# A change to a kernel

A Trainium2 kernel in Tile. Each change is traced through the code before it is run; then its result is given, and at the end why.

## The inputs

From the reference program:

~~~python
D_MODEL = 2048
BATCH = 1
SEQ = 256
DEPTH = 2
CHUNK = 64
Q_BLOCK = 128
N_A_LAYERS = DEPTH // 2
N_B_LAYERS = DEPTH - N_A_LAYERS
EPS = 1e-6
GLA_HEADS = 4
GLA_QK_DIM = D_MODEL // 2
GLA_V_DIM = D_MODEL
GLA_DK = GLA_QK_DIM // GLA_HEADS
GLA_DV = GLA_V_DIM // GLA_HEADS
GLA_GATE_RANK = 16
GLA_GATE_TAU = 16.0
GLA_IN_DIM = 2 * GLA_QK_DIM + 2 * GLA_V_DIM + GLA_GATE_RANK
SB_HEADS = 16
SB_HEAD_DIM = D_MODEL // SB_HEADS
SB_KV_HEADS = 4
SB_GROUP = SB_HEADS // SB_KV_HEADS
SB_KV_DIM = SB_KV_HEADS * SB_HEAD_DIM
D_FF = 4 * D_MODEL
kernel_name = "yoco_gla_stickbreaking_hybrid"
_first_inputs = setup_inputs
_narrow_inputs = setup_inputs
_drawn_inputs = setup_inputs
def setup_inputs(seed: int = 0) -> dict:
    key = jax.random.key(seed)
    ks = jax.random.split(key, 16)
    def nrm(k, shape, fan_in):
        return jax.random.normal(k, shape, jnp.float32) * (fan_in ** -0.5)
    def gain(k, shape):
        return 1.0 + 0.01 * jax.random.normal(k, shape, jnp.float32)
    return {
        "x": jax.random.normal(ks[0], (BATCH, SEQ, D_MODEL), jnp.float32),
        "norm1_g": gain(ks[1], (DEPTH, D_MODEL)),
        "norm2_g": gain(ks[2], (DEPTH, D_MODEL)),
        "gla_w_in": nrm(ks[3], (N_A_LAYERS, D_MODEL, GLA_IN_DIM), D_MODEL),
        "gla_w_gate_up": nrm(ks[4], (N_A_LAYERS, GLA_GATE_RANK, GLA_QK_DIM), GLA_GATE_RANK),
        "gla_b_gate": 0.1 * jax.random.normal(ks[5], (N_A_LAYERS, GLA_QK_DIM), jnp.float32),
        "gla_head_g": gain(ks[6], (N_A_LAYERS, GLA_DV)),
        "gla_w_out": nrm(ks[7], (N_A_LAYERS, GLA_V_DIM, D_MODEL), GLA_V_DIM),
        "kv_norm_g": gain(ks[8], (D_MODEL,)),
        "kv_w": nrm(ks[9], (D_MODEL, 2 * SB_KV_DIM), D_MODEL),
        "sb_w_q": nrm(ks[10], (N_B_LAYERS, D_MODEL, SB_HEADS * SB_HEAD_DIM), D_MODEL),
        "sb_w_out": nrm(ks[11], (N_B_LAYERS, SB_HEADS * SB_HEAD_DIM, D_MODEL), SB_HEADS * SB_HEAD_DIM),
        "mlp_w_up": nrm(ks[12], (DEPTH, D_MODEL, D_FF), D_MODEL),
        "mlp_w_down": nrm(ks[13], (DEPTH, D_FF, D_MODEL), D_FF),
        "final_g": gain(ks[14], (D_MODEL,)),
    }
def setup_inputs(seed=0):
    import zlib
    import numpy as np
    out = dict(_first_inputs(seed))
    spreads = {}
    factors = {'norm1_g': 4.491, 'norm2_g': 5.073, 'gla_head_g': 8.0, 'kv_norm_g': 8.0, 'final_g': 5.561}
    for name, (base, spread) in spreads.items():
        noise = np.random.default_rng([zlib.crc32(name.encode()), seed]).standard_normal(out[name].shape)
        drawn = base * np.exp(spread * noise) if base else spread * noise
        out[name] = __import__('jax').numpy.asarray(drawn.astype(out[name].dtype))
    for name, factor in factors.items():
        out[name] = (out[name] * factor).astype(out[name].dtype)
    return out
def setup_inputs(seed=0):
    out = dict(_narrow_inputs(seed))
    wider = {'norm2_g': 4.46, 'gla_head_g': 4.25, 'kv_norm_g': 9.81, 'final_g': 6.28}
    for name, times in wider.items():
        mean = out[name].mean()
        out[name] = (mean + times * (out[name] - mean)).astype(out[name].dtype)
    return out
def setup_inputs(seed=0):
    import zlib
    import numpy as np
    out = dict(_drawn_inputs(seed))
    spreads = {}
    factors = {}
    for name, (base, spread) in spreads.items():
        noise = np.random.default_rng([zlib.crc32(name.encode()), seed]).standard_normal(out[name].shape)
        drawn = base * np.exp(spread * noise) if base else spread * noise
        out[name] = __import__('jax').numpy.asarray(drawn.astype(out[name].dtype))
    for name, factor in factors.items():
        out[name] = (out[name] * factor).astype(out[name].dtype)
    return out
~~~

## The kernel

This version passes the check below. Lines that stand in the diff are not repeated here, as marked.

~~~python
import math
from contextlib import ExitStack
import concourse.bass as bass
import concourse.tile as tile
from concourse import mybir
# ... lines 6 to 12 stand in the diff
P = 128
D = 2048
KT = D // P
T = 256
NT = T // P
FF = 8192
NQ = FF // D
CH = 512
NCH = D // CH
EPS = 1e-6
GLA_H = 4
DK = 256
DV = 512
TAU = 16.0
LEVELS = (64, 32, 16, 8, 4, 2, 1)
KVH = 4
GRP = 4
HD = 128
@with_exitstack
# ... lines 32 to 37 stand in the diff
    wsp = ctx.enter_context(tc.tile_pool(name="wsp", bufs=3))
    tmp = ctx.enter_context(tc.tile_pool(name="tmp", bufs=12))
    half = ctx.enter_context(tc.tile_pool(name="half", bufs=4))
    stat = ctx.enter_context(tc.tile_pool(name="stat", bufs=3))
    psB = ctx.enter_context(tc.tile_pool(name="psB", bufs=2, space=bass.MemoryType.PSUM))
    psA = ctx.enter_context(tc.tile_pool(name="psA", bufs=4, space=bass.MemoryType.PSUM))
    psM = ctx.enter_context(tc.tile_pool(name="psM", bufs=2, space=bass.MemoryType.PSUM))
    def t512(name, dt=F32):
# ... lines 46 to 78 stand in the diff
            def low():
                PE.matmul(ps[:, 0:T], wl[:, o:o + P], act[:, kt, 0:T], start=False, stop=False)
            if first:
                high()
                low()
# ... lines 84 to 108 stand in the diff
        y = stat.tile([P, n], F32, tag=f"rs_y{n}", name="rs_y")
        z = stat.tile([P, n], F32, tag=f"rs_z{n}", name="rs_z")
        S.activation(y, u, AF.Ln)
        S.activation(y, y, AF.Exp, scale=-0.5)
        V.tensor_tensor(z, y, y, op=ALU.mult)
        V.tensor_tensor(z, z, u, op=ALU.mult)
        V.tensor_scalar(z, z, -0.5, 1.5, op0=ALU.mult, op1=ALU.add)
        V.tensor_tensor(out, y, z, op=ALU.mult)
# ... lines 117 to 169 stand in the diff
    def spread(col, out, scale):
        ps = psm("spread")
        for t in range(NT):
            dg = half.tile([P, P], F32, tag="dg", name="dg", bufs=2)
            V.tensor_scalar(dg, ident, col[:, t:t + 1], scale, op0=ALU.mult, op1=ALU.mult)
            PE.matmul(ps[:, t * P:(t + 1) * P], ones, dg, start=t == 0, stop=t == NT - 1,
                      skip_group_check=True)
        V.tensor_copy(out, ps[:, 0:T])
    def feed(c, targets):
        for j2 in range(2):
            ps = psm("tr")
            for j in range(2):
                f = c * 4 + j2 * 2 + j
                for t in range(NT):
                    PE.transpose(ps[:, j * T + t * P:j * T + (t + 1) * P], h[:, t, f * P:(f + 1) * P], ident)
            for j in range(2):
                f = c * 4 + j2 * 2 + j
                src = ps[:, j * T:(j + 1) * T]
                for act, gi in targets:
                    g = gains[:, gi, f:f + 1]
# ... lines 190 to 234 stand in the diff
        for f in range(2):
            ft = 2 * hd + f
            PE.matmul(psg[:, f * T:(f + 1) * T], wgate[:, ft * P:(ft + 1) * P], alow,
                      start=f == 0, stop=f == 1, skip_group_check=True)
        for f in range(2):
            ft = 2 * hd + f
# ... lines 241 to 313 stand in the diff
                PE.matmul(po, st[0], vv[0], start=True, stop=True)
            else:
                PE.matmul(po, sx, vv[0], start=True, stop=False)
                PE.matmul(po, st[1], vv[1], start=False, stop=True)
# ... lines 318 to 329 stand in the diff
                for t in range(NT):
                    c = (j2 * 2 + j) * P
                    PE.transpose(ps[:, j * T + t * P:j * T + (t + 1) * P], gs[t][:, c:c + P], ident)
            f = hd * 4 + j2 * 2
# ... lines 334 to 354 stand in the diff
                V.scalar_tensor_tensor(y, s, 0.0, s, op0=ALU.max, op1=ALU.mult)
# ... lines 356 to 371 stand in the diff
        r = stat.tile([P, NT], F32, tag="rstd", name=name)
        rstd_of(ssq, r)
        r2 = stat.tile([P, NT], F32, tag="rstd2", name=name + "2")
        V.tensor_tensor(r2, r, r, op=ALU.mult)
# ... lines 376 to 383 stand in the diff
        if c == 0:
# ... lines 385 to 455 stand in the diff
        if c == 0:
            fg = actp.tile([P, D], F32, tag="act", name="fg")
            nc.gpsimd.dma_start(fg, a["final_g"].partition_broadcast(P))
            holder["fg"] = fg
# ... lines 460 to 466 stand in the diff
            hc = h[:, t, c * CH:(c + 1) * CH]
            if t == 0:
                V.tensor_scalar(hc, hc, rstd[:, t:t + 1], None, op0=ALU.mult)
            else:
                S.activation(hc, hc, AF.Copy, scale=rstd[:, t:t + 1])
            nc.sync.dma_start(a["out"][t * P:(t + 1) * P, c * CH:(c + 1) * CH], hc)
def _stationary(w):
    import numpy as np
    k, f = w.shape
    return np.ascontiguousarray(
        w.reshape(k // P, P, f // P, P).transpose(2, 1, 0, 3).reshape(f // P, P, k)
    )
def _moving(w):
    import numpy as np
    k, f = w.shape
    return np.ascontiguousarray(
        w.reshape(k // 512, 4, P, f // CH, CH).transpose(3, 0, 2, 1, 4).reshape(f // CH, k // 512, P, 4 * CH)
    )
def _lay_out(i):
    import numpy as np
    r = {}
    x = np.ascontiguousarray(i["x"][0])
    r["x"] = x
    r["xT"] = np.ascontiguousarray(x.T.reshape(KT, P, T).transpose(1, 0, 2))
    w_in = i["gla_w_in"][0]
    r["w_q"] = _stationary(w_in[:, 0:1024])
# ... lines 493 to 499 stand in the diff
    r["w_out"] = _moving(i["gla_w_out"][0])
    r["w_sk"] = _stationary(i["kv_w"][:, 0:512])
    r["w_sv"] = _moving(i["kv_w"][:, 512:1024])
    r["w_sq"] = _stationary(i["sb_w_q"][0])
    r["w_so"] = _moving(i["sb_w_out"][0])
    for n in range(2):
        r[f"w_up{n}"] = _stationary(i["mlp_w_up"][n])
        r[f"w_down{n}"] = np.stack([_moving(i["mlp_w_down"][n][q * D:(q + 1) * D]) for q in range(NQ)])
    g = [i["norm1_g"][0], i["norm2_g"][0], i["kv_norm_g"], i["norm1_g"][1], i["norm2_g"][1]]
# ... lines 509 to 522 stand in the diff
    import concourse.bacc as bacc
    from concourse.bass_utils import run_bass_kernel_spmd
    nc = bacc.Bacc("TRN2", target_bir_lowering=False, num_devices=1)
    arrays, args = {}, {}
    for name, arr in _lay_out({k: np.asarray(v) for k, v in inputs.items()}).items():
        arrays[f"in_{name}"] = arr
        args[name] = nc.dram_tensor(f"in_{name}", arr.shape, mybir.dt.from_np(arr.dtype), kind="ExternalInput").ap()
    args["out"] = nc.dram_tensor("out_0", (T, D), F32, kind="ExternalOutput").ap()
    with tile.TileContext(nc) as tc:
        yoco_kernel(tc, args)
    r = run_bass_kernel_spmd(nc, [arrays], core_ids=[0])
    return r.results[0]["out_0"].reshape(1, T, D)
~~~

## The check

Each version is built for the chip and then run in the instruction-level simulator with its race detector on. The run must end, and the outputs must be finite and agree with the reference within bounds. A version can fail by a data race, a semaphore race, a deadlock, NaN or inf, wrong values, a read of memory that it has not written, or a refusal by the build. The simulator fills memory that was never written with NaN and refuses most reads of bytes that still belong to an earlier tile. Tile gives a tile its slot at its first write; tiles of one tag take their slots in the order in which the code first writes them, while other ready work may be reordered; a deadlock over slots is found when the kernel is built.

## Change 1, to the kernel above

~~~diff
--- before.py
+++ after.py
@@ -6,7 +6,7 @@
 from concourse._compat import with_exitstack
 F32 = mybir.dt.float32
 F32R = mybir.dt.float32r
-U8 = mybir.dt.uint8
+U32 = mybir.dt.uint32
 AF = mybir.ActivationFunctionType
 ALU = mybir.AluOpType
 AX = mybir.AxisListType
@@ -32,6 +32,7 @@
 def yoco_kernel(ctx: ExitStack, tc: tile.TileContext, a: dict):
     nc = tc.nc
     V, S, PE = nc.vector, nc.scalar, nc.tensor
+    S.preload_act_table_set("natural_log_exp_and_others")
     const = ctx.enter_context(tc.tile_pool(name="const", bufs=1))
     actp = ctx.enter_context(tc.tile_pool(name="actp", bufs=2))
     wraw = ctx.enter_context(tc.tile_pool(name="wraw", bufs=3))
@@ -46,33 +47,80 @@
         return tmp.tile([P, 512], dt, tag="t512", name=name)
     def t256(name):
         return half.tile([P, T], F32, tag="t256", name=name)
-    def psb(name):
-        return psB.tile([P, 512], F32, tag="psB", name=name)
-    def psa(name):
-        return psA.tile([P, 512], F32, tag="psA", name=name)
     def psm(name):
         return psM.tile([P, 512], F32, tag="psM", name=name)
     def act_tile(name, pool=None):
         return (pool or actp).tile([P, KT, 2 * T], F32R, tag="act", name=name)
-    def weight_unit(src):
-        raw = wraw.tile([P, 2048], F32, tag="raw", name="raw")
-        nc.sync.dma_start(raw, src)
-        out = []
-        for i in range(2):
-            part = raw[:, i * 1024:(i + 1) * 1024]
+    pending = []
+    def pump(n=1):
+        for _ in range(n):
+            while pending:
+                try:
+                    next(pending[0])
+                    break
+                except StopIteration:
+                    pending.pop(0)
+    def drain():
+        while pending:
+            pump()
+    def out_order(w):
+        return [w[c, i] for c in (0, 1) for i in range(3)] + [w[c, 3] for c in (0, 1)] + \
+            [w[c, i] for c in (2, 3) for i in range(4)]
+    def mlp_order(up, down):
+        r = []
+        for q in range(NQ):
+            r += [up[q * KT + f] for f in range(KT)]
+            r += [down[q, c, i] for c in range(NCH) for i in range(4)]
+        return r
+    plan = []
+    for hd in range(GLA_H):
+        plan += [a["w_q"][2 * hd], a["w_q"][2 * hd + 1], a["w_k"][2 * hd], a["w_k"][2 * hd + 1]]
+        if hd == 0:
+            plan.append(a["w_a"])
+        plan += [a["w_v"][hd, i] for i in range(4)] + [a["w_r"][hd, i] for i in range(4)]
+    plan += out_order(a["w_out"])
+    plan += mlp_order(a["w_up0"], a["w_down0"])
+    plan += [a["w_sk"][n] for n in range(KVH)] + [a["w_sv"][0, i] for i in range(4)]
+    plan += [a["w_sq"][f] for f in range(KT)]
+    plan += out_order(a["w_so"])
+    plan += mlp_order(a["w_up1"], a["w_down1"])
+    state = {"n": 0, "raw": None, "place": None}
+    ready = []
+    def prefetch():
+        i = state["n"]
+        if i == 2 * len(plan):
+            return
+        state["n"] += 1
+        if i % 2 == 0:
+            raw = wraw.tile([P, 2048], F32, tag="raw", name="raw")
+            if i < 4:
+                for j in range(2):
+                    nc.sync.dma_start(raw[:, j * 1024:(j + 1) * 1024], plan[i // 2][:, j * 1024:(j + 1) * 1024])
+            else:
+                nc.sync.dma_start(raw, plan[i // 2])
+            state["raw"] = raw
+        part = state["raw"][:, (i % 2) * 1024:(i % 2 + 1) * 1024]
+        if state["place"] is None:
             wh = wsp.tile([P, 1024], F32R, tag="wh", name="wh")
             wl = wsp.tile([P, 1024], F32R, tag="wl", name="wl")
-            S.copy(wh, part)
-            V.tensor_tensor(wl, part, wh.bitcast(F32), op=ALU.subtract)
-            out.append((wh, wl))
-        return out
-    def unit_t(src, act, name, width=P, halves=None):
-        ps = psb(name)
-        halves = weight_unit(src) if halves is None else halves
-        per = KT // len(halves)
+        else:
+            wh, wl = state["place"].pop(0)
+        S.copy(wh, part)
+        V.tensor_tensor(wl, part, wh.bitcast(F32), op=ALU.subtract)
+        ready.append((wh, wl))
+    def next_half():
+        while len(ready) < 3:
+            n = len(ready)
+            prefetch()
+            if len(ready) == n:
+                break
+        return ready.pop(0)
+    def unit_t(act, name):
+        ps = psB.tile([P, 512], F32, tag="psB", name=name)
         for kt in range(KT):
-            wh, wl = halves[kt // per]
-            o = (kt % per) * P
+            if kt % 8 == 0:
+                wh, wl = next_half()
+            o = (kt % 8) * P
             first, last = kt == 0, kt == KT - 1
             def high():
                 PE.matmul(ps, wh[:, o:o + P], act[:, kt, :], start=first, stop=last)
@@ -84,25 +132,34 @@
             else:
                 low()
                 high()
+            if kt % 8 == 7:
+                pump()
         return ps
     def joined(ps, out, rows=P):
         lo = t256("lo")
         S.copy(lo[0:rows], ps[0:rows, T:2 * T])
         V.tensor_tensor(out, ps[0:rows, 0:T], lo[0:rows], op=ALU.add)
-    def chunk_n(srcs, act, name):
-        pss = [psa(f"{name}{t}") for t in range(NT)]
-        for kg, src in enumerate(srcs):
-            parts = weight_unit(src)
-            for k4 in range(4):
-                kt = kg * 4 + k4
-                wh, wl = parts[k4 // 2]
-                o = (k4 % 2) * CH
-                for t in range(NT):
-                    xh = act[:, kt, t * P:(t + 1) * P]
-                    xl = act[:, kt, T + t * P:T + (t + 1) * P]
-                    PE.matmul(pss[t], xh, wh[:, o:o + CH], start=kt == 0, stop=False)
-                    PE.matmul(pss[t], xl, wh[:, o:o + CH], start=False, stop=False)
-                    PE.matmul(pss[t], xh, wl[:, o:o + CH], start=False, stop=kt == KT - 1)
+    def banks(name):
+        return [psA.tile([P, 512], F32, tag="psA", name=f"{name}{t}") for t in range(NT)]
+    def half_n(pss, act, kt0, part, tiles=range(NT)):
+        wh, wl = part
+        for k in range(2):
+            kt = kt0 + k
+            o = k * CH
+            for t in tiles:
+                xh = act[:, kt, t * P:(t + 1) * P]
+                xl = act[:, kt, T + t * P:T + (t + 1) * P]
+                PE.matmul(pss[t], xh, wh[:, o:o + CH], start=kt == 0, stop=False)
+                PE.matmul(pss[t], xl, wh[:, o:o + CH], start=False, stop=False)
+                PE.matmul(pss[t], xh, wl[:, o:o + CH], start=False, stop=kt == KT - 1)
+    def unit_n(pss, act, kg):
+        for i in range(2):
+            half_n(pss, act, 4 * kg + 2 * i, next_half())
+            pump()
+    def chunk_n(act, name):
+        pss = banks(name)
+        for kg in range(4):
+            unit_n(pss, act, kg)
         return pss
     def rsqrt(u, out):
         n = u.shape[1]
@@ -117,53 +174,59 @@
     ident = const.tile([P, P], F32, name="ident")
     ones = const.tile([P, P], F32, name="ones")
     upper = const.tile([P, P], F32, name="upper")
-    smask = const.tile([P, P], F32, name="smask")
+    sbias = const.tile([P, P], F32, name="sbias")
     gains = const.tile([P, 5, KT], F32, name="gains")
     bgate = const.tile([P, 8], F32, name="bgate")
     gla = ExitStack()
     glap = gla.enter_context(tc.tile_pool(name="glap", bufs=1))
-    long = gla.enter_context(tc.tile_pool(name="long", bufs=11))
-    lmask = glap.tile([P, 8 * P], U8, name="lmask")
+    lmask = glap.tile([P, len(LEVELS) * 64], F32, name="lmask")
     wgate = glap.tile([16, 1024], F32, name="wgate")
     headg = glap.tile([P, DV], F32, name="headg")
-    scanm = glap.tile([P, 2 * T], U8, name="scanm")
+    scanm = glap.tile([P, 2 * T], F32, name="scanm")
     alow = glap.tile([16, T], F32, name="alow")
-    def g512(name):
-        return long.tile([P, 512], F32, tag="g512", name=name)
+    def g512(kind, bufs, name):
+        return glap.tile([P, 512], F32, tag=kind, name=name, bufs=bufs)
     h = const.tile([P, NT, D], F32, name="h")
     G_N1A, G_N2A, G_KV, G_N1B, G_N2B = range(5)
-    nc.gpsimd.dma_start(gains, a["gains"])
+    nc.scalar.dma_start(gains, a["gains"])
     xg = act_tile("xg")
-    for i in range(2):
-        xr = wraw.tile([P, 8, T], F32, tag="raw", name="xr")
-        for j in range(2):
-            nc.scalar.dma_start(xr[:, 4 * j:4 * j + 4], a["xT"][:, 8 * i + 4 * j:8 * i + 4 * j + 4])
-        for k in range(8):
-            kt = 8 * i + k
-            g = gains[:, G_N1A, kt:kt + 1]
-            S.activation(xg[:, kt, 0:T], xr[:, k], AF.Copy, scale=g)
-            V.scalar_tensor_tensor(xg[:, kt, T:2 * T], xr[:, k], g, xg[:, kt, 0:T].bitcast(F32),
-                                   op0=ALU.mult, op1=ALU.subtract)
+    xr = actp.tile([P, KT, T], F32, tag="act", name="xr")
+    for j in range(4):
+        nc.scalar.dma_start(xr[:, 4 * j:4 * j + 4], a["xT"][:, 4 * j:4 * j + 4])
+    def split_in(kt):
+        g = gains[:, G_N1A, kt:kt + 1]
+        hi = xg[:, kt, 0:T]
+        if kt % 4 == 1:
+            V.tensor_scalar(hi, xr[:, kt], g, None, op0=ALU.mult)
+        elif kt % 4 == 3:
+            nc.gpsimd.tensor_scalar(hi, xr[:, kt], g, None, op0=ALU.mult)
+        else:
+            S.activation(hi, xr[:, kt], AF.Copy, scale=g)
+        V.scalar_tensor_tensor(xg[:, kt, T:2 * T], xr[:, kt], g, hi.bitcast(F32), op0=ALU.mult, op1=ALU.subtract)
+    prefetch()
+    for kt in range(8):
+        split_in(kt)
+    prefetch()
+    for kt in range(8, KT):
+        split_in(kt)
     for t in range(NT):
-        nc.gpsimd.dma_start(h[:, t], a["x"][t * P:(t + 1) * P])
+        nc.scalar.dma_start(h[:, t], a["x"][t * P:(t + 1) * P])
+    V.memset(ones, 1.0)
+    V.memset(scanm, 1.0)
+    V.memset(scanm.rearrange("p (a t) -> p a t", t=P)[:, :, 0:1], 0.0)
     nc.gpsimd.dma_start(ident, a["ident"])
-    nc.gpsimd.dma_start(ones, a["ones"])
     nc.gpsimd.dma_start(wgate, a["w_gate"])
     nc.gpsimd.dma_start(bgate, a["b_gate"])
-    mraw = wraw.tile([P, 12 * P], F32, tag="raw", name="mraw")
-    nc.gpsimd.dma_start(mraw[:, 0:8 * P], a["lmask"])
-    nc.gpsimd.dma_start(mraw[:, 8 * P:12 * P], a["scanm"])
-    nc.gpsimd.tensor_copy(lmask, mraw[:, 0:8 * P])
-    nc.gpsimd.tensor_copy(scanm, mraw[:, 8 * P:12 * P])
+    nc.gpsimd.dma_start(lmask, a["lmask"])
     nc.gpsimd.dma_start(headg, a["head_g"].partition_broadcast(P))
     nc.gpsimd.dma_start(upper, a["upper"])
-    nc.gpsimd.dma_start(smask, a["smask"])
-    def squares(ssq, c):
-        for t in range(NT):
+    nc.gpsimd.dma_start(sbias, a["sbias"])
+    def squares(ssq, c, tiles=range(NT)):
+        for t in tiles:
             junk = t512("junk")
             S.activation(junk, h[:, t, c * CH:(c + 1) * CH], AF.Square, accum_out=ssq[:, t, c:c + 1])
-    def rstd_of(ssq, out):
-        u = stat.tile([P, NT], F32, tag="u", name="u")
+    def rstd_of(ssq, out, n=NT):
+        u = stat.tile([P, n], F32, tag=f"u{n}", name="u")
         V.reduce_sum(u, ssq, axis=AX.X)
         V.tensor_scalar(u, u, 1.0 / D, EPS, op0=ALU.mult, op1=ALU.add)
         rsqrt(u, out)
@@ -190,45 +253,23 @@
                     S.activation(act[:, f, 0:T], src, AF.Copy, scale=g)
                     V.scalar_tensor_tensor(act[:, f, T:2 * T], src, g, act[:, f, 0:T].bitcast(F32),
                                            op0=ALU.mult, op1=ALU.subtract)
-    ssq0 = stat.tile([P, NT, NCH], F32, tag="ssq", name="ssq0")
-    for c in range(NCH):
-        squares(ssq0, c)
     rstd0 = stat.tile([P, NT], F32, tag="rstd", name="rstd0")
-    rstd_of(ssq0, rstd0)
+    nrstd0 = stat.tile([P, NT], F32, tag="nrstd", name="nrstd0")
     rq2 = stat.tile([P, NT], F32, tag="rq2", name="rq2")
-    V.tensor_tensor(rq2, rstd0, rstd0, op=ALU.mult)
-    nrstd0 = stat.tile([P, NT], F32, tag="nrstd", name="nrstd0")
-    V.tensor_scalar(nrstd0, rstd0, -1.0, None, op0=ALU.mult)
     rbc0 = const.tile([P, T], F32, tag="rbc", name="rbc0")
-    spread(rstd0, rbc0, 1.0)
+    def first_rstd():
+        ssq0 = stat.tile([P, NT, NCH], F32, tag="ssq", name="ssq0")
+        for c in range(NCH):
+            squares(ssq0, c)
+            yield
+        rstd_of(ssq0, rstd0)
+        V.tensor_tensor(rq2, rstd0, rstd0, op=ALU.mult)
+        V.tensor_scalar(nrstd0, rstd0, -1.0, None, op0=ALU.mult)
+        yield
+        spread(rstd0, rbc0, 1.0)
     oT = act_tile("oT")
-    for hd in range(GLA_H):
-        qT = g512("qT").rearrange("p (f t) -> p f t", f=2)
-        kT = g512("kT").rearrange("p (f t) -> p f t", f=2)
-        for dst, src in ((qT, a["w_q"]), (kT, a["w_k"])):
-            for f in range(2):
-                ps = unit_t(src[2 * hd + f], xg, "qk")
-                joined(ps, dst[:, f])
-        if hd == 0:
-            raw = wraw.tile([P, 256], F32, tag="raw", name="rawa")
-            nc.sync.dma_start(raw, a["w_a"])
-            halves = []
-            for i in range(2):
-                part = raw[:, i * 128:(i + 1) * 128].rearrange("p (k c) -> p k c", c=16)
-                wh = wsp.tile([P, 1024], F32R, tag="wh", name="wha")
-                wl = wsp.tile([P, 1024], F32R, tag="wl", name="wla")
-                nc.gpsimd.memset(wh.bitcast(F32), 0.0)
-                nc.gpsimd.memset(wl.bitcast(F32), 0.0)
-                whv = wh.rearrange("p (k c) -> p k c", c=P)[:, :, 0:16]
-                wlv = wl.rearrange("p (k c) -> p k c", c=P)[:, :, 0:16]
-                S.copy(whv, part)
-                V.tensor_tensor(wlv, part, whv.bitcast(F32), op=ALU.subtract)
-                halves.append((wh, wl))
-            ps = unit_t(None, xg, "alow", halves=halves)
-            araw = t256("araw")
-            joined(ps, araw[0:16], rows=16)
-            V.tensor_tensor(alow, araw[0:16], rbc0[0:16], op=ALU.mult)
-        cum = g512("cum")
+    def scores(hd, qT, kT, st, sx):
+        cum = g512("cum", 2, "cum")
         ab = t512("ab")
         mn = t512("mn")
         psg = psm("gate")
@@ -241,73 +282,66 @@
             sl = slice(f * T, (f + 1) * T)
             S.activation(ab[:, sl], psg[:, sl], AF.Abs, bias=bgate[:, ft:ft + 1])
             V.tensor_scalar(mn[:, sl], psg[:, sl], bgate[:, ft:ft + 1], 0.0, op0=ALU.add, op1=ALU.min)
+        yield
         S.activation(ab, ab, AF.Exp, scale=-1.0)
         S.activation(ab, ab, AF.Ln, bias=1.0)
         V.tensor_tensor(mn, mn, ab, op=ALU.subtract)
+        yield
         V.tensor_tensor_scan(cum, scanm, mn, 0.0, op0=ALU.mult, op1=ALU.add)
+        yield
         cumv = cum.rearrange("p (f t) -> p f t", f=2)
-        def gram(ps, col, lhs, rhs, first, last):
-            for f in range(2):
-                PE.matmul(ps[:, col * P:(col + 1) * P], lhs(f), rhs(f),
-                          start=first and f == 0, stop=last and f == 1, skip_group_check=True)
         e = t512("e0").rearrange("p (f t) -> p f t", f=2)
         V.tensor_tensor(e[:, :, 0:P], cumv[:, :, P - 1:P].broadcast_to([P, 2, P]), cumv[:, :, 0:P], op=ALU.subtract)
         V.tensor_copy(e[:, :, P:T], cumv[:, :, P:T])
         S.activation(e, e, AF.Exp, scale=1.0 / TAU)
         V.tensor_tensor(e[:, :, 0:P], e[:, :, 0:P], kT[:, :, 0:P], op=ALU.mult)
         V.tensor_tensor(e[:, :, P:T], e[:, :, P:T], qT[:, :, P:T], op=ALU.mult)
+        yield
         psx = psm("cross")
-        gram(psx, 0, lambda f: e[:, f, 0:P], lambda f: e[:, f, P:T], True, True)
-        sx = half.tile([P, P], F32, tag="sx", name="sx", bufs=2)
-        S.copy(sx, psx[:, 0:P])
-        st = [half.tile([P, P], F32, tag=f"st{t}", name=f"st{t}", bufs=2) for t in range(NT)]
-        acc = [t512(f"acc{t}") for t in range(NT)]
-        for g in range(2):
-            pst = [psa(f"sc{t}") for t in range(NT)]
-            for i in range(4):
-                lv = 4 * g + i
-                if lv < len(LEVELS):
-                    s = LEVELS[lv]
-                    e = t512("e")
-                    ev = e.rearrange("p (a w s) -> p a w s", w=2, s=s)
-                    cv = cum.rearrange("p (a w s) -> p a w s", w=2, s=s)
-                    qv = qT.rearrange("p f t -> p (f t)").rearrange("p (a w s) -> p a w s", w=2, s=s)
-                    kv = kT.rearrange("p f t -> p (f t)").rearrange("p (a w s) -> p a w s", w=2, s=s)
-                    ref = cv[:, :, 0, s - 1:s].broadcast_to([P, 256 // s, s])
-                    V.tensor_tensor(ev[:, :, 0], ref, cv[:, :, 0], op=ALU.subtract)
-                    V.tensor_tensor(ev[:, :, 1], cv[:, :, 1], ref, op=ALU.subtract)
-                    S.activation(e, e, AF.Exp, scale=1.0 / TAU)
-                    V.tensor_tensor(ev[:, :, 0], ev[:, :, 0], kv[:, :, 0], op=ALU.mult)
-                    V.tensor_tensor(ev[:, :, 1], ev[:, :, 1], qv[:, :, 1], op=ALU.mult)
-                    e3 = e.rearrange("p (f t) -> p f t", f=2)
-                    lhs = rhs = lambda f, t: e3[:, f, t * P:(t + 1) * P]
+        for i in range(3):
+            for f in range(2):
+                if i < 2:
+                    lhs, rhs = kT[:, f, i * P:(i + 1) * P], qT[:, f, i * P:(i + 1) * P]
                 else:
-                    lhs = lambda f, t: kT[:, f, t * P:(t + 1) * P]
-                    rhs = lambda f, t: qT[:, f, t * P:(t + 1) * P]
-                for t in range(NT):
-                    gram(pst[t], i, lambda f: lhs(f, t), lambda f: rhs(f, t), i == 0, i == 3)
+                    lhs, rhs = e[:, f, 0:P], e[:, f, P:T]
+                PE.matmul(psx[:, i * P:(i + 1) * P], lhs, rhs, start=i == 0 and f == 0, stop=i == 2 and f == 1,
+                          skip_group_check=True)
+        for t in range(NT):
+            V.tensor_tensor(st[t], psx[:, t * P:(t + 1) * P], ident, op=ALU.mult)
+        S.copy(sx, psx[:, 2 * P:3 * P])
+        yield
+        for lv, s in enumerate(LEVELS):
+            if lv % 4 == 0:
+                ps = psm("lev").rearrange("p (l t c) -> p l t c", l=4, t=NT)
+            n = min(4, len(LEVELS) - lv // 4 * 4)
+            e = t512("e")
+            ev = e.rearrange("p (a w s) -> p a w s", w=2, s=s)
+            cv = cum.rearrange("p (a w s) -> p a w s", w=2, s=s)
+            qv = qT.rearrange("p f t -> p (f t)").rearrange("p (a w s) -> p a w s", w=2, s=s)
+            kv = kT.rearrange("p f t -> p (f t)").rearrange("p (a w s) -> p a w s", w=2, s=s)
+            ref = cv[:, :, 0, s - 1:s].broadcast_to([P, 256 // s, s])
+            V.tensor_tensor(ev[:, :, 0], ref, cv[:, :, 0], op=ALU.subtract)
+            V.tensor_tensor(ev[:, :, 1], cv[:, :, 1], ref, op=ALU.subtract)
+            S.activation(e, e, AF.Exp, scale=1.0 / TAU)
+            V.tensor_tensor(ev[:, :, 0], ev[:, :, 0], kv[:, :, 0], op=ALU.mult)
+            V.tensor_tensor(ev[:, :, 1], ev[:, :, 1], qv[:, :, 1], op=ALU.mult)
             for t in range(NT):
-                if g == 0:
-                    V.tensor_tensor(acc[t], pst[t], lmask[:, 0:512], op=ALU.mult)
-                else:
-                    m2 = t512("m2")
-                    V.tensor_tensor(m2, pst[t], lmask[:, 512:1024], op=ALU.mult)
-                    V.tensor_tensor(acc[t], acc[t], m2, op=ALU.add)
-                    V.tensor_tensor(acc[t][:, 0:256], acc[t][:, 0:256], acc[t][:, 256:512], op=ALU.add)
-                    V.tensor_tensor(st[t], acc[t][:, 0:128], acc[t][:, 128:256], op=ALU.add)
-        ps = chunk_n([a["w_v"][hd, i] for i in range(4)], xg, "v")
-        vv = [g512(f"v{t}") for t in range(NT)]
-        for t in range(NT):
-            V.tensor_scalar(vv[t], ps[t], rq2[:, t:t + 1], DK ** -0.5, op0=ALU.mult, op1=ALU.mult)
-        ps = chunk_n([a["w_r"][hd, i] for i in range(4)], xg, "r")
-        gs = [g512(f"gs{t}") for t in range(NT)]
-        for t in range(NT):
-            sg = t512("sg")
-            S.activation(sg, ps[t], AF.Exp, scale=nrstd0[:, t:t + 1])
-            V.tensor_scalar(sg, sg, 1.0, None, op0=ALU.add)
-            V.reciprocal(sg, sg)
-            V.scalar_tensor_tensor(gs[t], ps[t], rstd0[:, t:t + 1], headg, op0=ALU.mult, op1=ALU.mult)
-            V.tensor_tensor(gs[t], gs[t], sg, op=ALU.mult)
+                for f in range(2):
+                    et = e[:, f * T + t * P:f * T + (t + 1) * P]
+                    PE.matmul(ps[:, lv % 4, t], et, et.rearrange("p (a w s) -> p a w s", w=2, s=s)[:, :, 1],
+                              start=lv % 4 == 0 and t == 0 and f == 0, stop=lv % 4 == n - 1 and t == 1 and f == 1,
+                              skip_group_check=True)
+            yield
+            if lv % 4 == n - 1:
+                for l in range(n):
+                    r = LEVELS[lv - n + 1 + l]
+                    m = lmask[:, (lv - n + 1 + l) * 64:(lv - n + 2 + l) * 64].bitcast(U32)
+                    for t in range(NT):
+                        V.copy_predicated(st[t].rearrange("p (a w s) -> p a w s", w=2, s=r)[:, :, 1],
+                                          m.rearrange("p (a s) -> p a s", s=r),
+                                          ps[:, l, t].rearrange("p (a s) -> p a s", s=r))
+                yield
+    def outputs(hd, st, sx, vv, gs):
         for t in range(NT):
             po = psm("o")
             if t == 0:
@@ -318,12 +352,14 @@
             junk = t512("junk")
             so = stat.tile([P, 1], F32, tag="so", name="so")
             S.activation(junk, po, AF.Square, accum_out=so)
+            yield
             V.tensor_scalar(so, so, rstd0[:, t:t + 1], 1.0 / DV, op0=ALU.mult, op1=ALU.mult)
             V.tensor_scalar(so, so, rstd0[:, t:t + 1], EPS, op0=ALU.mult, op1=ALU.add)
             fo = stat.tile([P, 1], F32, tag="fo", name="fo")
             rsqrt(so, fo)
             V.tensor_tensor(fo, fo, rstd0[:, t:t + 1], op=ALU.mult)
             V.scalar_tensor_tensor(gs[t], po, fo, gs[t], op0=ALU.mult, op1=ALU.mult)
+            yield
         for j2 in range(2):
             ps = psm("otr")
             for j in range(2):
@@ -334,21 +370,63 @@
             pv = ps.rearrange("p (j t) -> p j t", j=2)
             S.copy(oT[:, f:f + 2, 0:T], pv)
             V.tensor_tensor(oT[:, f:f + 2, T:2 * T], pv, oT[:, f:f + 2, 0:T].bitcast(F32), op=ALU.subtract)
-    gla.close()
-    actc = ctx.enter_context(tc.tile_pool(name="actc", bufs=1))
-    def out_proj(w, act, targets, ssq):
-        for c in range(NCH):
-            ps = chunk_n([w[c, i] for i in range(4)], act, "op")
+            yield
+    pending.append(first_rstd())
+    for hd in range(GLA_H):
+        qT = g512("qk", 4, "qT").rearrange("p (f t) -> p f t", f=2)
+        kT = g512("qk", 4, "kT").rearrange("p (f t) -> p f t", f=2)
+        for dst in (qT, kT):
+            for f in range(2):
+                joined(unit_t(xg, "qk"), dst[:, f])
+        if hd == 0:
+            ps = unit_t(xg, "alow")
+            drain()
+            araw = t256("araw")
+            joined(ps, araw[0:16], rows=16)
+            V.tensor_tensor(alow, araw[0:16], rbc0[0:16], op=ALU.mult)
+        st = [half.tile([P, P], F32, tag=f"st{t}", name=f"st{t}", bufs=2) for t in range(NT)]
+        sx = half.tile([P, P], F32, tag="sx", name="sx", bufs=2)
+        pending.append(scores(hd, qT, kT, st, sx))
+        ps = chunk_n(xg, "v")
+        vv = [g512("vv", 2, f"v{t}") for t in range(NT)]
+        for t in range(NT):
+            V.tensor_scalar(vv[t], ps[t], rq2[:, t:t + 1], DK ** -0.5, op0=ALU.mult, op1=ALU.mult)
+        ps = chunk_n(xg, "r")
+        gs = [g512("gs", 3, f"gs{t}") for t in range(NT)]
+        for t in range(NT):
+            m = t512("m")
+            l = t512("l")
+            S.activation(m, ps[t], AF.Relu, scale=nrstd0[:, t:t + 1])
+            S.activation(l, ps[t], AF.Abs, scale=rstd0[:, t:t + 1])
+            S.activation(l, l, AF.Exp, scale=-1.0)
+            S.activation(l, l, AF.Ln, bias=1.0)
+            V.tensor_tensor(l, l, m, op=ALU.add)
+            S.activation(l, l, AF.Exp, scale=-1.0)
+            V.scalar_tensor_tensor(gs[t], ps[t], rstd0[:, t:t + 1], headg, op0=ALU.mult, op1=ALU.mult)
+            V.tensor_tensor(gs[t], gs[t], l, op=ALU.mult)
+        pending.append(outputs(hd, st, sx, vv, gs))
+    def out_proj(act, targets, ssq):
+        def finish(c, ps):
             for t in range(NT):
                 hc = h[:, t, c * CH:(c + 1) * CH]
                 V.tensor_tensor(hc, ps[t], hc, op=ALU.add)
             feed(c, targets)
             squares(ssq, c)
-    def mlp(w_up, w_down, act, rstd2, targets, ssq, after=None):
+        first = [banks("op") for _ in range(2)]
+        for pss in first:
+            for kg in range(3):
+                unit_n(pss, act, kg)
+        drain()
+        for c, pss in enumerate(first):
+            unit_n(pss, act, 3)
+            finish(c, pss)
+        for c in range(2, NCH):
+            finish(c, chunk_n(act, "op"))
+    def mlp(act, rstd2, ssq, after, last=None):
         for q in range(NQ):
             hT = act_tile("hT", actc if q % 2 else actp)
             for f in range(KT):
-                ps = unit_t(w_up[q * KT + f], act, "up")
+                ps = unit_t(act, "up")
                 s = t256("s")
                 joined(ps, s)
                 y = t256("y")
@@ -356,16 +434,16 @@
                 S.copy(hT[:, f, 0:T], y)
                 V.tensor_tensor(hT[:, f, T:2 * T], y, hT[:, f, 0:T].bitcast(F32), op=ALU.subtract)
             for c in range(NCH):
-                ps = chunk_n([w_down[q, c, i] for i in range(4)], hT, "dn")
+                if q == NQ - 1 and c == NCH - 1 and last is not None:
+                    last(hT)
+                    return
+                ps = chunk_n(hT, "dn")
                 for t in range(NT):
                     hc = h[:, t, c * CH:(c + 1) * CH]
                     V.scalar_tensor_tensor(hc, ps[t], rstd2[:, t:t + 1], hc, op0=ALU.mult, op1=ALU.add)
                 if q == NQ - 1:
                     squares(ssq, c)
-                    if after is not None:
-                        after(c)
-                    else:
-                        feed(c, targets)
+                    after(c)
     def stats(name):
         return stat.tile([P, NT, NCH], F32, tag="ssq", name=name)
     def squared_rstd(ssq, name):
@@ -376,8 +454,10 @@
         return r, r2
     ssq = stats("ssq1")
     xm = act_tile("xm")
-    out_proj(a["w_out"], oT, [(xm, G_N2A)], ssq)
+    out_proj(oT, [(xm, G_N2A)], ssq)
     _, r2 = squared_rstd(ssq, "rstd1")
+    gla.close()
+    actc = ctx.enter_context(tc.tile_pool(name="actc", bufs=1))
     ssq = stats("ssq2")
     holder = {}
     def feed_attention(c):
@@ -385,71 +465,77 @@
             holder["kv"] = act_tile("xkv")
             holder["q"] = act_tile("xq")
         feed(c, [(holder["kv"], G_KV), (holder["q"], G_N1B)])
-    mlp(a["w_up0"], a["w_down0"], xm, r2, None, ssq, after=feed_attention)
+    mlp(xm, r2, ssq, feed_attention)
     xkv, xq = holder["kv"], holder["q"]
     rstd, _ = squared_rstd(ssq, "rstd2")
     rbc = const.tile([P, T], F32, tag="rbc", name="rbc1")
     spread(rstd, rbc, HD ** -0.5)
     kTs = []
     for n in range(KVH):
-        ps = unit_t(a["w_sk"][n], xkv, "sk")
         kn = const.tile([P, T], F32, name=f"kn{n}")
-        joined(ps, kn)
+        joined(unit_t(xkv, "sk"), kn)
         kTs.append(kn)
-    ps = chunk_n([a["w_sv"][0, i] for i in range(4)], xkv, "sv")
+    ps = chunk_n(xkv, "sv")
     vs = [const.tile([P, 512], F32, name=f"vs{t}") for t in range(NT)]
     for t in range(NT):
         V.tensor_scalar(vs[t], ps[t], rstd[:, t:t + 1], None, op0=ALU.mult)
     oT2 = act_tile("oT2", actc)
-    mask4 = smask.rearrange("p (o t) -> p o t", o=1).broadcast_to([P, GRP, P])
+    bias4 = sbias.rearrange("p (o t) -> p o t", o=1).broadcast_to([P, GRP, P])
+    def sticks(n, qs):
+        for qt in range(NT):
+            ws = []
+            prev = None
+            for kt in range(qt, -1, -1):
+                pz = psm("z")
+                PE.matmul(pz, kTs[n][:, kt * P:(kt + 1) * P], qs[qt], start=True, stop=True)
+                rk = rstd[:, kt:kt + 1]
+                z = t512("z")
+                if kt == qt:
+                    V.scalar_tensor_tensor(z.rearrange("p (g t) -> p g t", g=GRP),
+                                           pz.rearrange("p (g t) -> p g t", g=GRP), rk, bias4,
+                                           op0=ALU.mult, op1=ALU.add)
+                else:
+                    S.activation(z, pz, AF.Copy, scale=rk)
+                yield
+                ab = t512("ab")
+                sp = t512("sp")
+                S.activation(ab, z, AF.Abs)
+                S.activation(ab, ab, AF.Exp, scale=-1.0)
+                S.activation(ab, ab, AF.Ln, bias=1.0)
+                S.activation(sp, z, AF.Relu)
+                V.tensor_tensor(sp, sp, ab, op=ALU.add)
+                yield
+                pt = psm("tail")
+                PE.matmul(pt, upper, sp, start=True, stop=prev is None)
+                if prev is not None:
+                    PE.matmul(pt, ones, prev, start=False, stop=True)
+                V.tensor_tensor(z, z, pt, op=ALU.subtract)
+                S.activation(z, z, AF.Exp)
+                ws.append((kt, z))
+                prev = sp
+                yield
+            po = psm("ao")
+            for i, (kt, w) in enumerate(ws):
+                PE.matmul(po, vs[kt][:, n * HD:(n + 1) * HD], w, start=i == 0, stop=i == len(ws) - 1)
+            pv = po.rearrange("p (g t) -> p g t", g=GRP)
+            dst = oT2[:, n * GRP:(n + 1) * GRP, qt * P:(qt + 1) * P]
+            S.copy(dst, pv)
+            V.tensor_tensor(oT2[:, n * GRP:(n + 1) * GRP, T + qt * P:T + (qt + 1) * P], pv, dst.bitcast(F32),
+                            op=ALU.subtract)
+            yield
     for n in range(KVH):
         qs = [t512(f"q{t}") for t in range(NT)]
         for g in range(GRP):
-            ps = unit_t(a["w_sq"][n * GRP + g], xq, "sq")
+            ps = unit_t(xq, "sq")
             s = t256("s")
             joined(ps, s)
             for t in range(NT):
                 V.tensor_tensor(qs[t][:, g * P:(g + 1) * P], s[:, t * P:(t + 1) * P],
                                 rbc[:, t * P:(t + 1) * P], op=ALU.mult)
-        for qt in range(NT):
-            po = psa("ao")
-            prev = None
-            for kt in range(qt, -1, -1):
-                diag = kt == qt
-                pz = psm("z")
-                PE.matmul(pz, kTs[n][:, kt * P:(kt + 1) * P], qs[qt], start=True, stop=True)
-                rk = rstd[:, kt:kt + 1]
-                ab = t512("zab")
-                sp = t512("zsp")
-                w = t512("zw")
-                S.activation(ab, pz, AF.Abs, scale=rk)
-                V.tensor_scalar(sp, pz, rk, 0.0, op0=ALU.mult, op1=ALU.max)
-                S.activation(ab, ab, AF.Exp, scale=-1.0)
-                S.activation(ab, ab, AF.Ln, bias=1.0)
-                V.tensor_tensor(sp, sp, ab, op=ALU.add)
-                V.scalar_tensor_tensor(w, pz, rk, sp, op0=ALU.mult, op1=ALU.subtract)
-                if diag:
-                    s3 = sp.rearrange("p (g t) -> p g t", g=GRP)
-                    V.tensor_tensor(s3, s3, mask4, op=ALU.mult)
-                pt = psm("tail")
-                PE.matmul(pt, upper, sp, start=True, stop=prev is None)
-                if prev is not None:
-                    PE.matmul(pt, ones, prev, start=False, stop=True)
-                V.tensor_tensor(w, w, pt, op=ALU.subtract)
-                S.activation(w, w, AF.Exp)
-                if diag:
-                    w3 = w.rearrange("p (g t) -> p g t", g=GRP)
-                    V.tensor_tensor(w3, w3, mask4, op=ALU.mult)
-                PE.matmul(po, vs[kt][:, n * HD:(n + 1) * HD], w, start=diag, stop=kt == 0)
-                prev = sp
-            pv = po.rearrange("p (g t) -> p g t", g=GRP)
-            dst = oT2[:, n * GRP:(n + 1) * GRP, qt * P:(qt + 1) * P]
-            S.copy(dst, pv)
-            V.tensor_tensor(oT2[:, n * GRP:(n + 1) * GRP, T + qt * P:T + (qt + 1) * P], pv, dst.bitcast(F32),
-                            op=ALU.subtract)
+        pending.append(sticks(n, qs))
     ssq = stats("ssq3")
     xm2 = act_tile("xm2")
-    out_proj(a["w_so"], oT2, [(xm2, G_N2B)], ssq)
+    out_proj(oT2, [(xm2, G_N2B)], ssq)
     _, r2 = squared_rstd(ssq, "rstd3")
     ssq = stats("ssq4")
     def scale_out(c):
@@ -460,7 +546,7 @@
         for t in range(NT):
             hc = h[:, t, c * CH:(c + 1) * CH]
             V.tensor_tensor(hc, hc, holder["fg"][:, c * CH:(c + 1) * CH], op=ALU.mult)
-    mlp(a["w_up1"], a["w_down1"], xm2, r2, None, ssq, after=scale_out)
+    mlp(xm2, r2, ssq, scale_out)
     rstd, _ = squared_rstd(ssq, "rstd4")
     for c in range(NCH):
         for t in range(NT):
@@ -493,7 +579,9 @@
     r["w_k"] = _stationary(w_in[:, 1024:2048])
     r["w_v"] = _moving(w_in[:, 2048:4096])
     r["w_r"] = _moving(w_in[:, 4096:6144])
-    r["w_a"] = np.ascontiguousarray(w_in[:, 6144:6160].reshape(KT, P, 16).transpose(1, 0, 2).reshape(P, KT * 16))
+    wide = np.zeros((D, P), np.float32)
+    wide[:, 0:16] = w_in[:, 6144:6160]
+    r["w_a"] = _stationary(wide)[0]
     r["w_gate"] = np.ascontiguousarray(i["gla_w_gate_up"][0])
     r["b_gate"] = np.ascontiguousarray(i["gla_b_gate"][0].reshape(8, P).T)
     r["head_g"] = np.ascontiguousarray(i["gla_head_g"][0])
@@ -509,14 +597,15 @@
     r["gains"] = np.ascontiguousarray(np.stack(g).reshape(5, KT, P).transpose(2, 0, 1))
     r["final_g"] = np.ascontiguousarray(i["final_g"])
     r["ident"] = np.eye(P, dtype=np.float32)
-    r["ones"] = np.ones((P, P), np.float32)
     at = np.arange(P)
     j, q = at[:, None], at[None, :]
-    r["upper"] = (j > q).astype(np.float32)
-    r["smask"] = (j < q).astype(np.float32)
-    lm = [(j // (2 * s) == q // (2 * s)) & (j // s % 2 == 0) & (q // s % 2 == 1) for s in LEVELS] + [j == q]
+    r["upper"] = (j >= q).astype(np.float32)
+    r["sbias"] = np.where(j < q, 0.0, -1e30).astype(np.float32)
+    lm = []
+    for s in LEVELS:
+        second = at[at // s % 2 == 1][None, :]
+        lm.append((j // (2 * s) == second // (2 * s)) & (j // s % 2 == 0))
     r["lmask"] = np.concatenate(lm, 1).astype(np.float32)
-    r["scanm"] = np.broadcast_to((np.arange(2 * T) % P != 0).astype(np.float32), (P, 2 * T)).copy()
     return r
 def kernel(**inputs):
     import numpy as np
~~~

### Trace

1. The hunks in order.
 - U8 becomes U32, and a table preload is added.
 - Weights come from one `plan`, through `prefetch`, `ready` and `next_half` (tags raw, wh, wl). A `pending` list of generators is advanced by `pump`.
 - `unit_t`, `half_n`, `unit_n` and `chunk_n` pump after each half unit. The banks are psB, psA and psM.
 - Constants: `sbias` replaces `smask`, `lmask` and `scanm` become F32, and `long` becomes tags in `glap`.
 - Input split: `xr` takes an actp slot.
 - GLA becomes the generators `first_rstd`, `scores` and `outputs`, with `copy_predicated` into `st`.
 - `out_proj` runs K groups 0 to 2 of two chunks before `drain()`. `gla.close()` moves below it.
 - `mlp` loses its sources. Attention becomes the generator `sticks`. Host layouts follow.

2. Weight order. The code consumes q, q, k, k, then w_a on head 0, then v, r. The plan lists the same. In `out_proj` the two first chunks take kg 0 to 2 each, then kg 3 of each, then chunks 2 and 3. `out_order` gives `(c in 0,1; i in 0..2)`, then `w[c, 3]`, then the rest. These match, and `mlp_order` matches the up and down loops.

3. Weight slots. `while len(ready) < 3` fills to three and pops one, so two waiting and one in use fill `bufs=3`. The next `prefetch` takes the slot of the half whose matmuls were already written in program order. No cycle follows.

4. actp with 2 slots. xg and xr take both. oT takes xr's slot, and xr's last reads are in `split_in`, before it. xm takes xg's slot after the last `chunk_n(xg, "r")`. hT for q=0 takes oT's slot and q=2 reuses it; xkv and xq follow q=2's hT and xm, both finished by then. oT2 in actc takes the slot of hT for q=3. Each needed release comes earlier in the code.

5. Space. `long` held 11 tiles of 2 KiB; the new kinds hold 2+4+2+3 = 11 as well. lmask grows from 1024 to 1792 bytes and scanm from 512 to 2048, about 2.3 KiB. The full total is not formed here. PSUM is 2+4+2 = 8 banks, unchanged.

6. PSUM groups in `scores`. `lev` is 4·2·64 = 512 columns, one bank. `start` is set on its first matmul only, and later ones write disjoint columns with bits clear, then accumulate for f=1. The Trainium skill's PSUM page gives that idiom for groups sharing a bank. The "cross" bank follows the same pattern over three 128-column blocks.

7. Masks. The lmask is 7·64 = 448 columns, as allocated. 1.0 viewed as U32 is nonzero, so it selects. `st[t]` is fully written by the ident product before the predicated copies. `copy_predicated` reads one PSUM tensor, with mask and output in SBUF; the Vector page allows one PSUM tensor input.

8. Does the -1e30 bias make NaN? z ≈ -1e30, Abs gives 1e30, Exp(-1e30) = 0, Ln(1) = 0, Relu = 0, so sp = 0. Then Exp(-1e30 - pt) = 0. All values are finite, and `upper` with j >= q includes the stick's own softplus, which replaces the removed subtraction.

9. GLA pump counts. `scores` yields 5 times before the levels, then 7 + 2, so 14. `chunk_n` pumps 8, so v and r give 16 and finish it. `outputs` yields 2·2 + 2 = 6, and the next head's four `unit_t` calls give 8 pumps, which finish it before its vv and gs slots are wanted. The drain at head 0 completes `first_rstd` before `rbc0` and `rq2` are read.

10. First `out_proj`. At entry only `outputs(3)` is pending. K groups 0 to 2 read `act[:, 0..11]`, the heads 0 to 2, all written in the code before. Group 3 comes after `drain()`. This closes for oT.

11. Does the same early start hold for oT2? `sticks` yields, for qt=0: 3 for one kt, plus 1 after the oT2 write, so 4. For qt=1: 2·3 + 1 = 7. That is 11 per head.
 `unit_t` pumps at kt 7 and 15, so a head's four calls pump 8 times. `sticks(n)` is appended after head n's own units. Heads 1, 2 and 3 therefore supply 24 pumps against 44 yields. The backlog grows, unlike in step 9.

12. Mapping pumps to yields: a finished generator is popped and the same pump goes on to the next, so pump k reaches yield k of the concatenation. sticks(0) covers 1 to 11, sticks(1) 12 to 22, sticks(2) 23 to 33, sticks(3) 34 to 44. At the end of the n loop 24 are done: sticks(2) is at its local yield 2 and has written nothing to oT2.

13. Now `out_proj(oT2, ...)`, first bank pair. kg=0 reads kt 0 to 3, written by sticks(0); pumps 25 and 26. kg=1 reads kt 4 to 7, written by sticks(1) through yield 22; pumps 27 and 28. Then kg=2, first half: `half_n(pss, act, 8, next_half())` is issued before pump 29. By 28, sticks(2) is at local yield 6. Its qt=0 write came at local 4, covering columns 0:128 and 256:384 of `oT2[:, 8:12]`. Its qt=1 write, `S.copy(dst, pv)` with `qt * P:(qt + 1) * P`, comes just before local 11, which is pump 33.

14. For t=1 that half takes `xh = act[:, kt, t * P:(t + 1) * P]`, which is `oT2[:, 8, 128:256]`, and `xl` at 384:512. Neither is written yet in program order. The second half, kt 10 and 11, comes after pump 29 and has the same gap. Can dependency tracking repair it? Tile follows accesses in traced order, so it sees a read with no earlier writer; the later write becomes a write after a read. `drain()` stands after both chunks' three groups, too late. The second pair reaches kg=2 at pump 34, past 33, so only chunk 0 is hit.

15. What is in those bytes? oT2 occupies the single actc slot, last filled by hT of q=3 in the first MLP. The part of oT2 in question still holds the earlier tile's data, which the simulator refuses to read.

16. tmp slots under the backlog. At most qs of three heads (6 tiles) plus z, z, sp, ab, sp (5) are live, 11 of 12. Allocation is from a free pool, so no slot deadlock is shown.

17. Weighing. The fault of steps 13 to 15 is set by Python trace order, so it occurs on every schedule. Unseen risks are the builder's acceptance of `preload_act_table_set` and of the GpSimd write to F32R, about which the Trainium skill does not say; a build refusal there would come first, but no line shows it. The forecast is a refused read of oT2 bytes still belonging to hT, in the second output projection.

Verdict before the run: it reads memory that it has not written, or goes out of bounds (chance of passing: 4 in 100).

### Result

The version read memory that it had not written, or went out of bounds.

~~~text
RuntimeError: Attempt to read data for sbuf tensor oT2_9539 (id: 1443) accessed memory that's potentially conflicting with
  - hT_7687 (line 53, id: 1166)
~~~

## Trying a fix

Steps 13 to 15 found it: oT2_9539 (id 1443) is read in K group 2 before `sticks(2)` writes its second query tile, while the slot holds hT_7687 (id 1166, line 53). All producers but the last must finish before `out_proj` reads; a wait there serves both calls.

~~~diff
--- before.py
+++ after.py
@@ -413,4 +413,6 @@
             feed(c, targets)
             squares(ssq, c)
+        while len(pending) > 1:
+            pump()
         first = [banks("op") for _ in range(2)]
         for pss in first:
~~~

Ten pumps take the count from 24 to 34, which pops `sticks(2)` and leaves only `sticks(3)`, whose K group 3 already follows `drain()`. The first call has one generator pending, so nothing changes there. No tile is added and the weight order stays. The remaining risk is a value or race fault behind the refused read, since nothing after it has run. Chance of passing: 85 in 100.

The patched version passed the check.

The run confirms the cause, and no further fault showed; the patched version was not run on a chip. The patch cures the fault. "All producers but the last must finish before `out_proj` reads" is too strong: `sticks(2)` is first needed at K group 2, reached four pumps later, so five extra pumps would do. The other five order more than the fault needs. The first call is unchanged.

## Why change 1 failed

The rule comes from the code: a generator's write exists for Tile only once it is pumped, so the traced order of write and read is fixed by counting pumps against yields. Before the change, attention was written inline, all of it ahead of `out_proj`.

A chip would be harmed (not run): the matmul precedes the write in traced order and would sum leftover hT values.

The trace in hindsight. The forecast was right. Steps 11 to 15 decided it: the 11 yields, the 24 pumps, yield 6 at pump 28 and the write in pump 33 all recount.

Step 9 is false in "The drain at head 0 completes `first_rstd`": it has 5 yields, so the sixth pump runs `spread`. Ten pumps precede that drain, which finds nothing pending.

Two smaller slips bear on nothing here. Step 7 credits the Vector page with the limit of one PSUM tensor input, which the PSUM page states. Step 1 says that `half_n` pumps, but it has no pump; `unit_n` pumps after calling it.

Step 17 left open whether the build accepts `preload_act_table_set` and the GpSimd write to F32R. The run reached a simulated read, so it did, and the patched version passed with both lines unchanged. Step 5 had no full space total; the build settles that too. Step 16 claimed only that no slot deadlock is shown, and none stopped the build.

To carry over. When work is deferred into generators pumped at intervals, count yields against pumps up to each consumer, and check that the producer of every slice read is traced before that read, not merely before a later drain. A schedule that closes for one producer (here 6 yields against 8 pumps) may not close for another through the same consumer (11 against 8).
